# A change to a kernel

A Trainium2 kernel in Tile. Each change is traced through the code before it is run; then its result is given, and at the end why.

## The inputs

From the reference program:

~~~python
D_MODEL = 1024
BATCH = 1
SEQ = 256
DEPTH = 2
D_MIX = D_MODEL
N_ATTN_HEADS = 8
HEAD_DIM = 64
D_ATTN = N_ATTN_HEADS * HEAD_DIM
D_LRU = D_MIX - D_ATTN
N_LRU_BLOCKS = 8
LRU_BLOCK = D_LRU // N_LRU_BLOCKS
CONV_WIDTH = 4
LRU_C = 8.0
DILATED_PATTERNS = ((128, 1), (512, 4), (2048, 16))
N_BUCKETS = 32
MAX_DISTANCE = 2048
D_IN = 3 * D_ATTN + 2 * D_LRU
D_FF_DENSE = 2816
N_EXPERTS = 8
TOP_K = 2
D_FF_EXPERT = 3584
N_DENSE = (DEPTH + 1) // 2
N_MOE = DEPTH // 2
DEEPNORM_ALPHA = (2.0 * DEPTH) ** 0.25
DEEPNORM_BETA = (8.0 * DEPTH) ** -0.25
LN_EPS = 1e-5
RMS_EPS = 1e-6
NEG_INF = -1e30
kernel_name = 'hybrid_rglru_dilated_attn_moe'
f32 = jnp.float32
_drawn_inputs = setup_inputs
def setup_inputs(seed: int = 0) -> dict:
    key = jax.random.key(seed)
    ks = jax.random.split(key, 24)
    nrm = lambda k, shape, scale: jax.random.normal(k, shape, f32) * scale
    a0 = jax.random.uniform(ks[9], (DEPTH, D_LRU), f32, minval=0.9, maxval=0.999)
    s0 = a0 ** (1.0 / LRU_C)
    return {
        'x': nrm(ks[0], (BATCH, SEQ, D_MODEL), 1.0),
        'w_in': nrm(ks[1], (DEPTH, D_MODEL, D_IN), D_MODEL ** -0.5),
        'conv_w': nrm(ks[2], (DEPTH, CONV_WIDTH, 1, D_LRU), CONV_WIDTH ** -0.5),
        'conv_b': nrm(ks[3], (DEPTH, D_LRU), 0.01),
        'w_a': nrm(ks[4], (DEPTH, N_LRU_BLOCKS, LRU_BLOCK, LRU_BLOCK), LRU_BLOCK ** -0.5),
        'b_a': nrm(ks[5], (DEPTH, D_LRU), 0.01),
        'w_x': nrm(ks[6], (DEPTH, N_LRU_BLOCKS, LRU_BLOCK, LRU_BLOCK), LRU_BLOCK ** -0.5),
        'b_x': nrm(ks[7], (DEPTH, D_LRU), 0.01),
        'lru_lambda': jnp.log(s0) - jnp.log1p(-s0),
        'rel_bias': nrm(ks[8], (N_BUCKETS, N_ATTN_HEADS), 0.5),
        'g_attn': 1.0 + nrm(ks[10], (DEPTH, D_ATTN), 0.02),
        'g_lru': 1.0 + nrm(ks[11], (DEPTH, D_LRU), 0.02),
        'w_out': nrm(ks[12], (DEPTH, D_MIX, D_MODEL), D_MIX ** -0.5 * DEEPNORM_BETA),
        'ln1_g': 1.0 + nrm(ks[13], (DEPTH, D_MODEL), 0.02),
        'ln1_b': nrm(ks[14], (DEPTH, D_MODEL), 0.01),
        'ln2_g': 1.0 + nrm(ks[15], (DEPTH, D_MODEL), 0.02),
        'ln2_b': nrm(ks[16], (DEPTH, D_MODEL), 0.01),
        'ffn_w_gate': nrm(ks[17], (N_DENSE, D_MODEL, D_FF_DENSE), D_MODEL ** -0.5),
        'ffn_w_up': nrm(ks[18], (N_DENSE, D_MODEL, D_FF_DENSE), D_MODEL ** -0.5),
        'ffn_w_down': nrm(ks[19], (N_DENSE, D_FF_DENSE, D_MODEL), D_FF_DENSE ** -0.5 * DEEPNORM_BETA),
        'router_w': nrm(ks[20], (N_MOE, D_MODEL, N_EXPERTS), D_MODEL ** -0.5),
        'moe_w_gate': nrm(ks[21], (N_MOE, N_EXPERTS, D_MODEL, D_FF_EXPERT), D_MODEL ** -0.5),
        'moe_w_up': nrm(ks[22], (N_MOE, N_EXPERTS, D_MODEL, D_FF_EXPERT), D_MODEL ** -0.5),
        'moe_w_down': nrm(ks[23], (N_MOE, N_EXPERTS, D_FF_EXPERT, D_MODEL), D_FF_EXPERT ** -0.5 * DEEPNORM_BETA),
    }
def setup_inputs(seed=0):
    import zlib
    import numpy as np
    out = dict(_drawn_inputs(seed))
    spreads = {}
    factors = {'b_a': 22.949, 'b_x': 8.0, 'g_attn': 6.386, 'g_lru': 11.953}
    for name, (base, spread) in spreads.items():
        noise = np.random.default_rng([zlib.crc32(name.encode()), seed]).standard_normal(out[name].shape)
        drawn = base * np.exp(spread * noise) if base else spread * noise
        out[name] = __import__('jax').numpy.asarray(drawn.astype(out[name].dtype))
    for name, factor in factors.items():
        out[name] = (out[name] * factor).astype(out[name].dtype)
    return out
~~~

## The kernel

This version passes the check below. Parts that the changes do not touch are left out, as marked.

~~~python
import math
from contextlib import ExitStack
import concourse.bass as bass
import concourse.tile as tile
from concourse import mybir
from concourse.bass import ds
from concourse._compat import with_exitstack
F32 = mybir.dt.float32
F32R = mybir.dt.float32r
I32 = mybir.dt.int32
AF = mybir.ActivationFunctionType
ALU = mybir.AluOpType
AX = mybir.AxisListType
P = 128
D = 1024
S = 256
H = 8
DA = 512
DIN = 2560
FD = 2816
FE = 3584
E = 8
DEPTH = 2
ALPHA = (2.0 * DEPTH) ** 0.25
LN_EPS = 1e-5
RMS_EPS = 1e-6
GELU_C = math.sqrt(2.0 / math.pi)
KC = D // P
UNSEL = 1024.0
NHI = 4
NM4 = 11
NM2 = 8
NW_BASE = 3
NW_MX = 3
NW_EXTRA = 7
LOOK = 2
class WeightStream:
    def __init__(self, tc, pool, units):
        self.nc = tc.nc
        self.units = units
        self.loaded = 0
        self.n_hi = 0
        self.n_lo = 0
        self.taken = 0
        self.w = {}
        self.hl = {}
        self.owner = {}
        self.free = [(pool, f"w{j}") for j in range(NW_BASE)]
        self.ring = {p: [(pool, f"{p}{j}") for j in range(NHI)] for p in ("hi", "lo")}
        self.first = None
    def add_ring(self, pool, n):
        self.free += [(pool, f"w{j}") for j in range(n)]
        self._fill()
    def shrink_lo(self):
        self.free.append(self.ring["lo"].pop(0))
        self._fill()
    def _tile(self, slot, i, kind, dt):
        return slot[0].tile([P, 2048], dt, name=f"{kind}{i}", tag=slot[1])
    def _split_tile(self, i, kind):
        slot = self.ring[kind].pop(0)
        self.ring[kind].append(slot)
        return self._tile(slot, i, kind, F32R)
    def _fill(self):
        while self.free and self.loaded < len(self.units):
            self._load()
    def _load(self):
        i = self.loaded
        src, dims, scale = self.units[i]
        self.owner[i] = self.free.pop(0)
        w = self._tile(self.owner[i], i, "w", F32)
        v = w.rearrange("p (k n) -> p k n", k=dims[0])
        if i == 0:
            n = dims[0] // 2
            for j in range(2):
                a = slice(j * n, (j + 1) * n)
                self.nc.sync.dma_start(v[:, a, :], src[:, a, :])
                self.first[0](j + 1)
        else:
            self.nc.sync.dma_start(v, src)
        self.w[i] = w
        self.loaded += 1
    def _parts(self, i):
        scale = self.units[i][2]
        m = 2 if i == 0 or scale is not None else 1
        n = 2048 // m
        return [(slice(j * n, (j + 1) * n), scale[j] if scale is not None else None) for j in range(m)]
    def _hi(self):
        i = self.n_hi
        while self.loaded <= i:
            self._load()
        w = self.w[i]
        hi = self._split_tile(i, "hi")
        for a, sc in self._parts(i):
            if sc is None:
                self.nc.scalar.activation(hi[:, a], w[:, a], AF.Copy)
            else:
                self.nc.scalar.activation(hi[:, a], w[:, a], AF.Copy, scale=sc)
            if i == 0:
                self.first[1](0)
        self.hl[i] = [hi]
        self.n_hi += 1
    def _lo(self, engine=None):
        i = self.n_lo
        while self.n_hi <= i:
            self._hi()
        V = engine or self.nc.vector
        w = self.w.pop(i)
        hi = self.hl[i][0]
        lo = self._split_tile(i, "lo")
        for a, sc in self._parts(i):
            if sc is None:
                V.tensor_tensor(out=lo[:, a], in0=w[:, a], in1=hi[:, a].bitcast(F32), op=ALU.subtract)
            else:
                V.scalar_tensor_tensor(lo[:, a], w[:, a], sc, hi[:, a].bitcast(F32),
                                       op0=ALU.mult, op1=ALU.subtract)
            if i == 0:
                self.first[1](1)
        self.hl[i].append(lo)
        self.n_lo += 1
        self.free.append(self.owner.pop(i))
        self._fill()
    def ahead_hi(self, n=LOOK):
        while self.n_hi < min(len(self.units), self.taken + n):
            self._hi()
    def ahead(self, n=LOOK):
        while self.n_lo < min(len(self.units), self.taken + n):
            self._lo()
    def next(self, look=LOOK):
        i = self.taken
        while self.n_lo <= i:
            self._lo()
        self.taken += 1
        self.ahead(look)
        hi, lo = self.hl.pop(i)
        k = self.units[i][1][0]
        return (hi.rearrange("p (k n) -> p k n", k=k), lo.rearrange("p (k n) -> p k n", k=k))
@with_exitstack
def trunk(ctx, tc, x, xT, w_in, w_out, prm, wbd, rb, ohc, cst, ln1_g, ln1_b, ln2_g, ln2_b,
          ffn_w_gate, ffn_w_up, ffn_w_down, router_w, moe_w_gate, moe_w_up, moe_w_down, out):
    nc = tc.nc
    V, A, T, G = nc.vector, nc.scalar, nc.tensor, nc.gpsimd
    base = ctx.enter_context(tc.tile_pool(name="base", bufs=1))
    ps = ctx.enter_context(tc.tile_pool(name="ps", bufs=1, space=bass.MemoryType.PSUM))
    dram = ctx.enter_context(tc.tile_pool(name="dram", bufs=1, space=bass.MemoryType.DRAM))
    ctx.enter_context(tc.manual_schedule())
    cnt = [0]
    def sm(shape=None):
        cnt[0] += 1
        t = ps.tile([P, 512], F32, name=f"sm{cnt[0]}", tag="sm", bufs=4)
        if shape:
            t = t.rearrange("p (a b) -> p a b", a=shape)
        return t
    bank_pool = [None, None]
    def banks():
        if bank_pool[0] is not None:
            bank_pool[0].close()
        cnt[0] += 1
        bank_pool[0] = ExitStack()
        bank_pool[1] = bank_pool[0].enter_context(
            tc.tile_pool(name=f"banks{cnt[0]}", bufs=1, space=bass.MemoryType.PSUM, reuse_waits="tile"))
    def halves():
        cnt[0] += 1
        return [bank_pool[1].tile([P, 512], F32, name=f"acc{cnt[0]}_{i}", tag="acc", bufs=4) for i in range(2)]
    def big(shape=None):
        cnt[0] += 1
        t = bank_pool[1].tile([P, 1024], F32, name=f"big{cnt[0]}", tag="big", bufs=2)
        if shape:
            t = t.rearrange("p (a b) -> p a b", a=shape)
        return t
    def mm(o, l, r, first, last):
        T.matmul(o, l, r, start=first, stop=last)
    units = []
    TS = [slice(0, P), slice(P, S)]
    HS = [slice(0, 512), slice(512, 1024)]
    def kblk(w, c0, n):
        return w[:, c0:c0 + n].rearrange("(k p) e -> p k e", p=P)
    def rblk(w, r0, n):
        return w[r0:r0 + n * P, :].rearrange("(k p) e -> p k e", p=P)
    def prm_col(L, i, c):
        j = L * 72 + i * 4 + c
        return prms[:, j:j + 1]
    def ln_col(L, which, gb, k):
        j = L * 72 + 40 + which * 16 + gb * 8 + k
        return prms[:, j:j + 1]
    def mixer_units(L):
        w = w_in[L]
        for c0 in (1536, 1792, 0, 256, 512, 768, 2048, 2304):
            units.append((kblk(w, c0, 256), (8, 256), None))
        for kh in range(2):
            units.append((w[kh * 512:(kh + 1) * 512, 1024:1536].rearrange("(k p) e -> p k e", p=P), (4, 512), None))
        for c in (4, 6, 0, 2):
            sc = [prm_col(L, 8 + (c + j) // 4, (c + j) % 4) for j in range(2)]
            units.append((rblk(w_out[L], c * P, 2), (2, 1024), sc))
    NB = FE // 512
    blocks = [(e, b) for e in range(E) for b in range(NB)]
# ... lines 196 to 204 left out
        def gu_src(w, e, b, kh):
            return w[0, e, kh * 512:(kh + 1) * 512, b * 512:(b + 1) * 512].rearrange("(k p) f -> p k f", p=P)
# ... lines 207 to 216 left out
    wpool = ctx.enter_context(tc.tile_pool(name="wpool", bufs=1))
    lnp = ctx.enter_context(tc.tile_pool(name="lnp", bufs=1))
    rt = ctx.enter_context(tc.tile_pool(name="rt", bufs=1))
    mx_stack = ExitStack()
    lnq = mx_stack.enter_context(tc.tile_pool(name="lnq", bufs=1))
    prms = lnq.tile([P, 144], F32, name="prms")
    all_units()
    U = WeightStream(tc, wpool, units)
    mxs = ExitStack()
    mxp = mxs.enter_context(tc.tile_pool(name="mxp", bufs=1, side="right"))
    xh = mxp.tile([P, KC, S], F32R, name="xh")
    xl = mxp.tile([P, KC, S], F32R, name="xl")
    ax = base.tile([P, 2, D], F32, name="ax")
    csts = base.tile([P, 384], F32, name="csts")
# ... lines 231 to 233 left out
    tri = mxp.tile([P, P], F32, name="tri")
    trir = base.tile([P, P], F32R, name="trir")
    onesr = base.tile([P, P], F32R, name="onesr")
    ones = base.tile([P, 2], F32, name="ones")
    mhalf = base.tile([P, 1], F32, name="mhalf")
# ... lines 239 to 241 left out
    bias_t = mxp.tile([P, H, S], F32, name="bias_t")
    rw = lnq.tile([P, KC, E], F32, name="rw")
    def row_bcast(v):
        return bass.AP(tensor=v.tensor, offset=v.offset, ap=[[0, P], [1, D]])
    def ln_params(g, b, L):
        tg = lnq.tile([P, D], F32, name=f"lng{cnt[0]}", tag="lng")
        tb = lnq.tile([P, D], F32, name=f"lnb{cnt[0]}", tag="lnb")
        cnt[0] += 1
        nc.sync.dma_start(tg, row_bcast(g[L]))
        nc.sync.dma_start(tb, row_bcast(b[L]))
        return tg, tb
    def rsqrt(o, ms, eps, scale):
        V.tensor_scalar(o, ms, scale, eps, op0=ALU.mult, op1=ALU.add)
        G.tensor_tensor(out=o, in0=o, in1=mhalf, op=ALU.pow)
    class LayerNorm:
        def __init__(self, r, gb, o):
            self.r, self.gb, self.o = r, gb, o
            self.st = lnp.tile([P, 2, 6], F32, name=f"st{cnt[0]}", tag="st", bufs=2)
            self.mv = lnp.tile([P, 2], F32, name=f"mv{cnt[0]}", tag="mv", bufs=2)
            cnt[0] += 1
        def stats(self, hf):
            V.bn_stats(self.st[:, hf, :], self.r[:, HS[hf]])
        def apply(self):
            r, mv = self.r, self.mv
            V.bn_aggr(mv, self.st)
            rsqrt(mv[:, 1:2], mv[:, 1:2], LN_EPS, 1.0)
            for n in HS:
                V.scalar_tensor_tensor(r[:, n], r[:, n], mv[:, 0:1], self.gb[0][:, n],
                                       op0=ALU.subtract, op1=ALU.mult)
            for n in HS:
                V.scalar_tensor_tensor(self.o[:, n], r[:, n], mv[:, 1:2], self.gb[1][:, n],
                                       op0=ALU.mult, op1=ALU.add)
    def transpose_x(y, q, emit):
        p = sm(4)
        for j in range(4):
            k = q * 4 + j
            T.transpose(p[:, j, :], y[:, k * P:(k + 1) * P], ident)
        emit(slice(q * 4, q * 4 + 4), p)
    def run(mms, between={}):
        for i, m in enumerate(mms):
            if i in between:
                between[i]()
            mm(*m)
    xt = [rt.tile([P, D], F32, name=f"xt{t}") for t in range(2)]
    nsp8 = base.tile([P, 2, 4], F32, name="nsp8")
    setup = ExitStack()
    sp_ = setup.enter_context(tc.tile_pool(name="setup", bufs=1, side="right"))
    xTs = sp_.tile([P, KC, S], F32, name="xTs")
    rbs = mxp.tile([33, H], F32, name="rbs")
    ohs = mxp.tile([33, 384], F32, name="ohs")
    vb = mxp.tile([H, 384], F32, name="vb")
    ev = base.tile([P, 2, 4], F32, name="ev")
    zv = base.tile([P, 2, 4], F32, name="zv")
    z2 = base.tile([P, 2, 4], F32, name="z2")
    sr = base.tile([P, 2, 4], F32, name="sr")
    def x_load(j):
        if j < 2:
            a = slice(j * 4, j * 4 + 4)
            nc.sync.dma_start(xTs[:, a, :], xT[:, a, :])
    xs = [0, 0]
    def x_split(part):
        j = xs[part]
        xs[part] += 1
        if j < 2:
            a = slice(j * 4, j * 4 + 4)
            if part == 0:
                A.activation(xh[:, a, :], xTs[:, a, :], AF.Copy)
            else:
                V.tensor_tensor(out=xl[:, a, :], in0=xTs[:, a, :], in1=xh[:, a, :].bitcast(F32), op=ALU.subtract)
    U.first = (x_load, x_split)
# ... lines 312 to 325 left out
        V.tensor_tensor(out=ev, in0=ev, in1=lam, op=ALU.max)
        A.activation(ev, ev, AF.Exp, scale=-1.0)
        V.tensor_scalar(zv, ev, 2.0, None, op0=ALU.add)
        V.reciprocal(z2, zv)
        V.tensor_tensor(out=zv, in0=ev, in1=z2, op=ALU.mult)
        V.tensor_tensor(out=z2, in0=zv, in1=zv, op=ALU.mult)
# ... lines 332 to 335 left out
        V.tensor_tensor(out=sr, in0=sr, in1=zv, op=ALU.mult)
        V.tensor_scalar(ev, lam, -1.0, 0.0, op0=ALU.mult, op1=ALU.max)
        V.tensor_scalar(sr, sr, 2.0, None, op0=ALU.mult)
        V.tensor_tensor(out=sr, in0=sr, in1=ev, op=ALU.add)
        V.tensor_scalar(nsp8, sr, -8.0, None, op0=ALU.mult)
    def bias_setup():
# ... lines 342 to 345 left out
        vd = dram.tile([H, 384], F32, name="vd")
        vr = dram.tile([P, H, 384], F32, name="vr")
# ... lines 348 to 353 left out
    def proj_unit(p, w, o):
        wh, wl = w
        for c in range(2):
            cs = slice(c * P, (c + 1) * P)
            for k in range(KC):
                mm(p[:, c, o], wh[:, k, cs], xh[:, k, o], k == 0, False)
                mm(p[:, c, o], wh[:, k, cs], xl[:, k, o], False, False)
                mm(p[:, c, o], wl[:, k, cs], xh[:, k, o], False, k == KC - 1)
    def project():
        p = sm(2)
        proj_unit(p, U.next(), slice(0, S))
        return p
    def first_projects(prev):
# ... lines 367 to 383 left out
        return res
    def transpose_pair(src):
        p = sm(2)
        for c in range(2):
            for t in range(2):
                T.transpose(p[:, c, TS[t]], src(t, c), ident)
        return p
    def down_mm(acc, first, last, lh, ll, wh, wl):
        for hf in range(2):
            mm(acc[hf], lh, wh[:, HS[hf]], first, False)
            mm(acc[hf], lh, wl[:, HS[hf]], False, False)
        for hf in range(2):
            mm(acc[hf], ll, wh[:, HS[hf]], False, last)
    def mixer(L, pool, prev):
        def mt(shape, name, dt=F32):
            n = math.prod(shape[1:])
            tag = {1024: "m4", 512: "m2"}.get(n, name)
            return pool.tile(shape, dt, name=f"{name}_{L}", tag=tag, bufs={"m4": NM4, "m2": NM2}.get(tag, 1))
# ... lines 402 to 406 left out
        def conv(j, p):
            for c in range(2):
                cc = 2 * j + c
                A.activation(uc[:, cc, :], p[:, c, :], AF.Identity, scale=prm_col(L, 3, cc), bias=prm_col(L, 4, cc))
                for w, sh in ((2, 1), (1, 2), (0, 3)):
                    V.scalar_tensor_tensor(uc[:, cc, sh:], p[:, c, :S - sh], prm_col(L, w, cc), uc[:, cc, sh:],
                                           op0=ALU.mult, op1=ALU.add)
        def project_to(dst, j, scale):
            p = project()
            A.activation(dst[:, 2 * j:2 * j + 2, :], p, AF.Copy, scale=scale)
# ... lines 417 to 448 left out
        V.tensor_tensor(out=rg, in0=av, in1=av, op=ALU.mult)
        V.scalar_tensor_tensor(th, rg, 1.0, th, op0=ALU.add, op1=ALU.mult)
        V.tensor_tensor(out=ig, in0=ig, in1=uc, op=ALU.mult)
        project_to(kT, 1, 1.0)
        A.activation(th, th, AF.Sqrt, scale=-0.25)
        V.tensor_tensor(out=ig, in0=ig, in1=th, op=ALU.mult)
# ... lines 455 to 458 left out
        def project_gate(j):
            p = project()
            o = slice(2 * j, 2 * j + 2)
            A.activation(gt[:, o, :], p, AF.Copy)
            A.activation(tg[:, o, :], p, AF.Square)
        project_gate(0)
# ... lines 465 to 467 left out
        Z = mt([P, 2, H], "Z")
        sc = []
        for par in range(2):
            pr = slice(par * 64, par * 64 + 64)
            s0 = sm(4)
            s1 = big(4)
            for c in range(4):
                mm(s0[:, c, :], qT[pr, c, 0:P], kT[pr, c, 0:P], True, True)
            for c in range(4):
                mm(s1[:, c, :], qT[pr, c, P:S], kT[pr, c, :], True, True)
            sc.append((s0, s1))
        def exps(par):
            for t, Pt in enumerate((P0[par], P1[par])):
                for c in range(4):
                    h = 2 * c + par
                    A.activation(Pt[:, c, :], Pt[:, c, :], AF.Exp, bias=mx[:, t, par, c:c + 1],
                                 accum_out=Z[:, t, h:h + 1])
        for par in range(2):
            s0, s1 = sc[par]
            hs = slice(par * 4, par * 4 + 4)
            V.tensor_tensor(out=P0[par], in0=s0, in1=bias_t[:, hs, P:S], op=ALU.add)
            V.tensor_reduce(out=mx[:, 0, par, :], in_=P0[par], op=ALU.max, axis=AX.X, negate=True)
# ... lines 490 to 497 left out
        V.tensor_scalar(tg, tg, 0.044715, 1.0, op0=ALU.mult, op1=ALU.add)
        V.tensor_tensor(out=tg, in0=tg, in1=gt, op=ALU.mult)
        A.activation(tg, tg, AF.Tanh, scale=GELU_C)
        V.scalar_tensor_tensor(gt, tg, 1.0, gt, op0=ALU.add, op1=ALU.mult)
        V.tensor_tensor(out=gt, in0=gt, in1=uc, op=ALU.mult)
        for kh in range(2):
            wh, wl = U.next(2 - kh)
            for t in range(2):
                for k in range(4):
                    kk = kh * 4 + k
                    mm(pv[t], xh[:, kk, TS[t]], wh[:, k, :], kk == 0, False)
                    mm(pv[t], xh[:, kk, TS[t]], wl[:, k, :], False, False)
                    mm(pv[t], xl[:, kk, TS[t]], wh[:, k, :], False, kk == KC - 1)
        for t in range(2):
            A.activation(vt[:, t, :], pv[t], AF.Copy)
        if L == DEPTH - 1:
            mxs.close()
            U.add_ring(moe_stack.enter_context(tc.tile_pool(name="wr", bufs=1, side="right",
                                                            reuse_waits="tile")), NW_MX)
        Lh = mt([P, 4, S], "Lh", F32R)
        Ll = mt([P, 4, S], "Ll", F32R)
        rl = mt([P, 2], "rl")
        ra = mt([P, 2], "ra")
        PTa = [mt([P, 2, 4, P], f"PTa{par}") for par in range(2)]
        PTb = [mt([P, 4, P], f"PTb{par}") for par in range(2)]
        A.activation(Lh, gt, AF.Copy)
        V.tensor_tensor(out=Ll, in0=gt, in1=Lh.bitcast(F32), op=ALU.subtract)
        for par in range(2):
            pa = big(8)
# ... lines 527 to 531 left out
            for c in range(4):
                T.transpose(pb[:, c, :], P1[par][:, c, P:S], ident)
            A.activation(PTa[par].rearrange("p j c q -> p (j c) q"), pa, AF.Copy)
            V.tensor_copy(PTb[par], pb)
        A.activation(tg, gt, AF.Square)
        V.reciprocal(Z, Z)
        r = [ax[:, t, :] for t in range(2)]
        pl = [None, None]
        def out_l(u):
            wh, wl = U.next(2)
            for t in range(2):
                if u == 0:
                    pl[t] = big(2)
                p = pl[t]
                for j in range(2):
                    c = 2 * u + j
                    down_mm((p[:, 0, :], p[:, 1, :]), c == 0, c == 3, Lh[:, c, TS[t]], Ll[:, c, TS[t]],
                            wh[:, j, :], wl[:, j, :])
        def out_r(t):
            V.scalar_tensor_tensor(r[t], pl[t].rearrange("p a b -> p (a b)"), rl[:, t:t + 1], r[t],
                                   op0=ALU.mult, op1=ALU.add)
        if L == 0:
            V.tensor_scalar(ax, ax, ALPHA, None, op0=ALU.mult)
        U.ahead(2)
        out_l(0)
# ... lines 557 to 565 left out
        O = mt([P, 2, H, 64], "O")
# ... lines 567 to 595 left out
        def mms(t, hf):
            p = pas[t][hf] = sm()
            n = HS[hf]
            m = []
            for c in range(4):
                wh, wl = wA[c // 2]
                m.append((p, Ah[:, c, TS[t]], wh[:, c % 2, n], c == 0, False))
                m.append((p, Ah[:, c, TS[t]], wl[:, c % 2, n], False, False))
            for c in range(4):
                m.append((p, Al[:, c, TS[t]], wA[c // 2][0][:, c % 2, n], False, c == 3))
            return m
        def add(t, hf):
            n = HS[hf]
            V.scalar_tensor_tensor(r[t][:, n], pas[t][hf], ra[:, t:t + 1], r[t][:, n], op0=ALU.mult, op1=ALU.add)
        return mms, add, gb
    def dense(pool, prev):
        nfp = FD // 256
        def split(src):
            hhl = pool.tile([P, 2, 2, S], F32R, name=f"hhl{cnt[0]}", tag="m4", bufs=NM4)
            cnt[0] += 1
            A.activation(hhl[:, 0], src, AF.Copy)
            V.tensor_tensor(out=hhl[:, 1], in0=src, in1=hhl[:, 0].bitcast(F32), op=ALU.subtract)
            return hhl
        def glu(pg, pu):
            sg = pool.tile([P, 2, S], F32, name=f"sg{cnt[0]}", tag="m2", bufs=NM2)
            A.activation(sg, pg, AF.Silu)
            V.tensor_tensor(out=sg, in0=sg, in1=pu, op=ALU.mult)
            return split(sg)
        def down(fp, t, w, hhl):
            for j in range(2):
                down_mm(acc[t], fp == 0 and j == 0, fp == nfp - 1 and j == 1,
                        hhl[:, 0, j, TS[t]], hhl[:, 1, j, TS[t]], w[0][:, j, :], w[1][:, j, :])
        px = first_projects(prev)
        banks()
        gb = ln_params(ln2_g, ln2_b, 0)
        acc = [halves(), halves()]
        sg = pool.tile([P, 2, S], F32, name="sgx", tag="m2", bufs=NM2)
        for t in range(2):
            A.activation(sg[:, t, :], px[t][:, 0, :], AF.Silu)
            V.tensor_tensor(out=sg[:, t, :], in0=sg[:, t, :], in1=px[t][:, 1, :], op=ALU.mult)
        for fp in range(1, nfp):
            pg = project()
            if fp == 1:
                hprev = split(transpose_pair(lambda t, c: sg[:, t, c * P:(c + 1) * P]))
            pu = project()
            if fp == nfp - 1:
                U.ahead(3)
            hcur = glu(pg, pu)
            if fp < nfp - 1:
                w = U.next()
                for t in range(2):
                    down(fp - 1, t, w, hprev)
            hprev, hold = hcur, hprev
        U._lo(G)
        w = [U.next(1), U.next(0)]
        hh = [hold, hprev]
        def mms(t, hf):
            n = HS[hf]
            m = []
            for c in range(4):
                h, (wh, wl) = hh[c // 2], w[c // 2]
                m.append((acc[t][hf], h[:, 0, c % 2, TS[t]], wh[:, c % 2, n], False, False))
                m.append((acc[t][hf], h[:, 0, c % 2, TS[t]], wl[:, c % 2, n], False, False))
                m.append((acc[t][hf], h[:, 1, c % 2, TS[t]], wh[:, c % 2, n], False, c == 3))
            return m
        def add(t, hf):
            n = HS[hf]
            V.tensor_tensor(out=ax[:, t, n], in0=ax[:, t, n], in1=acc[t][hf], op=ALU.add)
        return mms, add, gb
    setup.close()
    moe_stack = ExitStack()
    mpool = mx_stack.enter_context(tc.tile_pool(name="mpool", bufs=1))
    def x_emit(t):
        def emit(a, p):
            h = xh[:, a, TS[t]]
            A.activation(h, p, AF.Copy)
            V.tensor_tensor(out=xl[:, a, TS[t]], in0=p, in1=h.bitcast(F32), op=ALU.subtract)
        return emit
    def scaled(t):
        A.activation(ax[:, t, :], xt[t], AF.Copy, scale=ALPHA)
    def boundary(f):
        mms, add, gb = f
        ln = [LayerNorm(ax[:, t, :], gb, xt[t]) for t in range(2)]
        for hf in range(2):
            run(mms(0, hf))
            add(0, hf)
            ln[0].stats(hf)
        ln[0].apply()
        run(mms(1, 0))
        add(1, 0)
        ln[1].stats(0)
        run(mms(1, 1), {8: lambda: transpose_x(xt[0], 0, x_emit(0)), 11: lambda: transpose_x(xt[0], 1, x_emit(0))})
        U.ahead_hi(3)
        scaled(0)
        add(1, 1)
        ln[1].stats(1)
        ln[1].apply()
        def rest():
            U.ahead(2)
            scaled(1)
        return [lambda: transpose_x(xt[1], 0, x_emit(1)), lambda: transpose_x(xt[1], 1, x_emit(1)), rest]
    f = mixer(0, mpool, None)
    f = dense(mpool, f)
    f = mixer(1, mpool, f)
    xf = [mpool.tile([P, 4, S], F32, name=f"xf{q}", tag="m4", bufs=NM4) for q in range(2)]
    def xf_emit(t):
        def emit(a, p):
            A.activation(xf[a.start // 4][:, :, TS[t]], p, AF.Copy)
        return emit
    mms, add, gb = f
    ln = [LayerNorm(ax[:, t, :], gb, xt[t]) for t in range(2)]
    for t in range(2):
        for hf in range(2):
            run(mms(t, hf))
            add(t, hf)
            ln[t].stats(hf)
        ln[t].apply()
    plg = sm()
    for t in range(2):
        for q in range(2):
            transpose_x(xt[t], q, xf_emit(t))
        for k in range(KC):
            mm(plg[:, t * E:(t + 1) * E], xf[k // 4][:, k % 4, TS[t]], rw[:, k, :], k == 0, k == KC - 1)
        scaled(t)
        if t == 0:
            U._hi()
    U.ahead_hi(4)
    mx_stack.close()
    banks()
    ep = moe_stack.enter_context(tc.tile_pool(name="ep", bufs=1, reuse_waits="tile"))
    wx = moe_stack.enter_context(tc.tile_pool(name="wx", bufs=1, side="right", reuse_waits="tile"))
    U.add_ring(wx, NW_EXTRA)
    for i in range(2):
        U._lo(G)
    lg = rt.tile([P, 2, E], F32, name="lg")
    cmp = ep.tile([P, 2, E, 2, E], F32, name="cmp", tag="oht")
    rank = rt.tile([P, 2, E], F32, name="rank")
    sel = rt.tile([P, 2, E], F32R, name="sel")
    pr = rt.tile([P, 2, E], F32, name="pr")
    pos = rt.tile([P, 2, E], F32, name="pos")
    mxl = rt.tile([P, 2], F32, name="mxl")
    zs = rt.tile([P, 2], F32, name="zs")
    cntf = rt.tile([P, 1], F32, name="cntf")
    cnti = rt.tile([1, 1], I32, name="cnti")
# ... lines 740 to 742 left out
    V.tensor_tensor(out=cmp[:, :, :, 0, :], in0=lj, in1=le, op=ALU.is_equal)
    V.tensor_tensor(out=cmp[:, :, :, 0, :], in0=cmp[:, :, :, 0, :], in1=jmask, op=ALU.mult)
    V.tensor_tensor(out=cmp[:, :, :, 1, :], in0=lj, in1=le, op=ALU.is_gt)
    V.tensor_reduce(out=rank, in_=cmp.rearrange("p t e a j -> p t e (a j)"), op=ALU.add, axis=AX.X)
    V.tensor_scalar(sel, rank, 1.5, None, op0=ALU.is_lt)
# ... lines 748 to 752 left out
    def one_hot(pool, posc, name):
        oh = pool.tile([P, 2, P], F32, name=name, tag="oh")
        for t in range(2):
            V.tensor_scalar(oh[:, t, :], iota, posc(t), None, op0=ALU.is_equal)
        return oh
    def gather(oh, dst):
        for q in range(2):
            p = sm(4)
            for j in range(4):
                k = q * 4 + j
                for t in range(2):
                    mm(p[:, j, :], xt[t][:, k * P:(k + 1) * P], oh[:, t, :], t == 0, t == 1)
            dst(q, p)
    def transposed_one_hot(pool, oh, name):
        p = sm()
        for t in range(2):
            T.transpose(p[:, t * P:(t + 1) * P], oh[:, t, :], ident)
        oht = pool.tile([P, 2, P], F32R, name=name, tag="oht")
        V.tensor_copy(oht, p[:, 0:2 * P].rearrange("p (t n) -> p t n", t=2))
        return oht
    def y_split(pool, a, name):
        y = [pool.tile([P, 512], F32R, name=f"{name}{i}", tag=f"y{i}") for i in range(2)]
        A.activation(y[0], a, AF.Copy)
        V.tensor_tensor(out=y[1], in0=a, in1=y[0].bitcast(F32), op=ALU.subtract)
        return y
    def combine(oht, y, hf, prc):
        for t in range(2):
            p = sm()
            mm(p, oht[:, t, :], y[0], True, False)
            mm(p, oht[:, t, :], y[1], False, True)
            V.scalar_tensor_tensor(ax[:, t, HS[hf]], p, prc(t), ax[:, t, HS[hf]], op0=ALU.mult, op1=ALU.add)
    st = {}
    ohe = {}
    def expert_one_hot(e):
        ohe[e] = one_hot(ep, lambda t: pos[:, t, e:e + 1], f"oh{e}")
    def start_expert(e):
        gh = ep.tile([P, KC, P], F32R, name=f"gh{e}", tag="gh")
        gl = ep.tile([P, KC, P], F32R, name=f"gl{e}", tag="gl")
        def dst(q, p):
            a = slice(q * 4, q * 4 + 4)
            A.activation(gh[:, a, :], p, AF.Copy)
            V.tensor_tensor(out=gl[:, a, :], in0=p, in1=gh[:, a, :].bitcast(F32), op=ALU.subtract)
        gather(ohe[e], dst)
        st[e] = (gh, gl)
    def moe_project(gh, gl, between=None):
        p = sm()
        for kh in range(2):
            wh, wl = U.next()
            if kh == 1 and between is not None:
                between()
            for k in range(4):
                kk = kh * 4 + k
                mm(p, gh[:, kk, :], wh[:, k, :], kk == 0, False)
                mm(p, gh[:, kk, :], wl[:, k, :], False, False)
                mm(p, gl[:, kk, :], wh[:, k, :], False, kk == KC - 1)
        return p
    acc = {}
    def transpose_block(e, b, h):
        p = sm(4)
        for j in range(4):
            T.transpose(p[:, j, :], h[:, j * P:(j + 1) * P], ident)
        hh = ep.tile([P, 4, P], F32R, name=f"hh{e}_{b}", tag="hh")
        hl = ep.tile([P, 4, P], F32R, name=f"hl{e}_{b}", tag="hl")
        A.activation(hh, p, AF.Copy)
        V.tensor_tensor(out=hl, in0=p, in1=hh.bitcast(F32), op=ALU.subtract)
        return hh, hl
    def down_block(e, b, h, hh, hl):
        if b == 0:
            acc[e] = halves()
        a = acc[e]
        for u in range(2):
            wh, wl = U.next()
            for j in range(2):
                c = u * 2 + j
                first = b == 0 and c == 0
                last = b == NB - 1 and c == 3
                for hf in range(2):
                    n = slice(hf * 512, (hf + 1) * 512)
                    mm(a[hf], hh[:, c, :], wh[:, j, n], first, False)
                    mm(a[hf], hh[:, c, :], wl[:, j, n], False, False)
                for hf in range(2):
                    n = slice(hf * 512, (hf + 1) * 512)
                    mm(a[hf], hl[:, c, :], wh[:, j, n], False, last)
    def finish_expert(e):
        oht = transposed_one_hot(ep, ohe[e], f"oht{e}")
        for hf in range(2):
            y = y_split(ep, acc[e][hf], f"y{e}_{hf}_")
            yield
            combine(oht, y, hf, lambda t: pr[:, t, e:e + 1])
    expert_one_hot(0)
    V.tensor_reduce(out=mxl, in_=lg, op=ALU.max, axis=AX.X, negate=True)
    for t in range(2):
        A.activation(pr[:, t, :], lg[:, t, :], AF.Exp, bias=mxl[:, t:t + 1])
    A.activation(zs, mxl, AF.Silu)
    U.ahead(4)
# ... lines 848 to 851 left out
    V.tensor_reduce(out=cntf, in_=pc[:, 0:E], op=ALU.max, axis=AX.X)
    V.tensor_copy(cnti, cntf[0:1, 0:1])
    V.tensor_tensor(out=pr, in0=pr, in1=selv, op=ALU.mult)
    V.tensor_reduce(out=zs, in_=pr, op=ALU.add, axis=AX.X)
    V.reciprocal(zs, zs)
    V.tensor_tensor(out=pr, in0=pr, in1=zs[:, :, None].to_broadcast([P, 2, E]), op=ALU.mult)
    pend = None
    for e, b in blocks:
        gh, gl = st[e]
        hhl = []
        pg = moe_project(gh, gl, None if pend is None else lambda: hhl.extend(transpose_block(*pend)))
        h = ep.tile([P, 512], F32, name=f"h{e}_{b}", tag="h")
        A.activation(h, pg, AF.Silu)
        if b == 1 and e > 0:
            next(fin)
        pu = moe_project(gh, gl)
        V.tensor_tensor(out=h, in0=h, in1=pu, op=ALU.mult)
        if b == NB - 1 and e + 1 < E:
            start_expert(e + 1)
            expert_one_hot(e)
        if pend is not None:
            down_block(*pend, *hhl)
            if b == 1 and e > 0:
                next(fin, None)
            if b == 0:
                fin = finish_expert(e - 1)
                next(fin)
        if b == 2:
            expert_one_hot(min(e + 1, E - 1))
        pend = (e, b, h)
    down_block(*pend, *transpose_block(*pend))
    gbt = wpool.tile([P, 2, D], F32, name="gb2", tag="w0")
    nc.sync.dma_start(gbt[:, 0, :], row_bcast(ln2_g[1]))
    nc.sync.dma_start(gbt[:, 1, :], row_bcast(ln2_b[1]))
    gb2 = (gbt[:, 0, :], gbt[:, 1, :])
    for _ in finish_expert(E - 1):
        pass
    moe_stack.close()
    mc = nc.values_load(cnti[0:1, 0:1], min_val=0, max_val=S)
    with tc.If(mc > P):
        with tc.For_i(0, E, 1) as e:
            with tc.tile_pool(name="ov", bufs=1) as ov, tc.tile_pool(name="ow", bufs=2) as ow:
                pc = ov.tile([P, 2], F32, name="pc")
                wc = ov.tile([P, 2], F32, name="wc")
                for src, dst in ((pos, pc), (pr, wc)):
                    V.tensor_copy(dst[:, :, None], src[:, :, ds(e, 1)])
                V.tensor_scalar(pc, pc, -float(P), None, op0=ALU.add)
                oh = one_hot(ov, lambda t: pc[:, t:t + 1], "oho")
                gx = ov.tile([P, KC, P], F32, name="gx")
                def dst(q, p):
                    A.activation(gx[:, q * 4:q * 4 + 4, :], p, AF.Copy)
                gather(oh, dst)
                oacc = halves()
                for b in range(NB):
                    pgu = []
                    for w in (moe_w_gate, moe_w_up):
                        p = sm()
                        for kh in range(2):
                            wt = ow.tile([P, 4, 512], F32, name=f"wo{cnt[0]}", tag="wo")
                            nc.sync.dma_start(wt, w[0, ds(e, 1), kh * 512:(kh + 1) * 512, b * 512:(b + 1) * 512]
                                              .rearrange("o (k p) f -> p (o k) f", p=P))
                            for k in range(4):
                                kk = kh * 4 + k
                                mm(p, gx[:, kk, :], wt[:, k, :], kk == 0, kk == KC - 1)
                        pgu.append(p)
                    h = ov.tile([P, 512], F32, name=f"ho{b}", tag="ho")
# ... lines 918 to 922 left out
                    hT = ov.tile([P, 4, P], F32, name=f"hT{b}", tag="hT")
                    A.activation(hT, p, AF.Copy)
                    for u in range(2):
                        wt = ow.tile([P, 2, D], F32, name=f"wd{b}_{u}", tag="wo")
                        r0 = b * 512 + u * 256
                        nc.sync.dma_start(wt, moe_w_down[0, ds(e, 1), r0:r0 + 256, :]
                                          .rearrange("o (k p) d -> p (o k) d", p=P))
                        for j in range(2):
                            c = u * 2 + j
                            for hf in range(2):
                                mm(oacc[hf], hT[:, c, :], wt[:, j, hf * 512:(hf + 1) * 512],
                                   b == 0 and c == 0, b == NB - 1 and c == 3)
                oht = transposed_one_hot(ov, oh, "ohto")
                for hf in range(2):
                    combine(oht, y_split(ov, oacc[hf], f"yo{hf}_"), hf, lambda t: wc[:, t:t + 1])
    for t in range(2):
        ln = LayerNorm(ax[:, t, :], gb2, xt[t])
        for hf in range(2):
            ln.stats(hf)
        ln.apply()
        nc.sync.dma_start(out[t * P:(t + 1) * P, :], xt[t])
    bank_pool[0].close()
_NAMES = ["x", "xT", "w_in", "w_out", "prm", "wbd", "rb", "ohc", "cst", "ln1_g", "ln1_b", "ln2_g", "ln2_b",
          "ffn_w_gate", "ffn_w_up", "ffn_w_down", "router_w", "moe_w_gate", "moe_w_up", "moe_w_down"]
def _layout(i):
    import numpy as np
    f = np.float32
    a = {k: np.ascontiguousarray(v) for k, v in i.items()}
    r = {k: a[k] for k in _NAMES if k in a}
    x = a["x"].reshape(S, D)
    r["x"] = x
    r["xT"] = np.ascontiguousarray(x.T.reshape(KC, P, S).transpose(1, 0, 2))
    def cols(v):
        return v.reshape(-1, 4, P).transpose(2, 0, 1).reshape(P, -1)
    prm = []
    for L in range(DEPTH):
        prm.append(cols(np.concatenate([a["conv_w"][L, :, 0], a["conv_b"][L][None], a["b_a"][L][None],
                                        a["b_x"][L][None], a["lru_lambda"][L][None], a["g_attn"][L][None],
                                        a["g_lru"][L][None]])))
        prm += [a[n][L].reshape(KC, P).T for n in ("ln1_g", "ln1_b", "ln2_g", "ln2_b")]
    r["prm"] = np.ascontiguousarray(np.concatenate(prm, axis=1))
    wbd = np.zeros((DEPTH, P, 2, 4, P), f)
    for g, n in enumerate(("w_a", "w_x")):
        for c in range(4):
            for s in range(2):
                o = slice(s * 64, s * 64 + 64)
                wbd[:, o, g, c, o] = a[n][:, 2 * c + s]
    r["wbd"] = wbd
# ... lines 971 to 988 left out
    cst[:, 256:384] = np.tile((np.arange(8)[None] < np.arange(8)[:, None]).reshape(1, 64), 2)
    r["cst"] = cst
    return r
def kernel(**inputs):
# ... lines 993 to 998 left out
    for name in _NAMES:
        v = data[name]
        arrays[f"in_{name}_dram"] = v
        args.append(nc.dram_tensor(f"in_{name}_dram", v.shape, mybir.dt.from_np(v.dtype), kind="ExternalInput").ap())
    args.append(nc.dram_tensor("out_0_dram", (S, D), F32, kind="ExternalOutput").ap())
# ... lines 1004 to 1008 left out
~~~

## The check

Each version is built for the chip and then run in the instruction-level simulator with its race detector on. The run must end, and the outputs must be finite and agree with the reference within bounds. A version can fail by a data race, a semaphore race, a deadlock, NaN or inf, wrong values, a read of memory that it has not written, or a refusal by the build. The simulator fills memory that was never written with NaN and refuses most reads of bytes that still belong to an earlier tile. Tile gives a tile its slot at its first write; tiles of one tag take their slots in the order in which the code first writes them, while other ready work may be reordered; a deadlock over slots is found when the kernel is built.

## Change 1, to the kernel above

~~~diff
--- before.py
+++ after.py
@@ -55,7 +55,8 @@
         self.free.append(self.ring["lo"].pop(0))
         self._fill()
     def _tile(self, slot, i, kind, dt):
-        return slot[0].tile([P, 2048], dt, name=f"{kind}{i}", tag=slot[1])
+        k, n = self.units[i][1]
+        return slot[0].tile([P, k, n], dt, name=f"{kind}{i}", tag=slot[1])
     def _split_tile(self, i, kind):
         slot = self.ring[kind].pop(0)
         self.ring[kind].append(slot)
@@ -68,22 +69,26 @@
         src, dims, scale = self.units[i]
         self.owner[i] = self.free.pop(0)
         w = self._tile(self.owner[i], i, "w", F32)
-        v = w.rearrange("p (k n) -> p k n", k=dims[0])
-        if i == 0:
-            n = dims[0] // 2
-            for j in range(2):
-                a = slice(j * n, (j + 1) * n)
-                self.nc.sync.dma_start(v[:, a, :], src[:, a, :])
-                self.first[0](j + 1)
-        else:
-            self.nc.sync.dma_start(v, src)
         self.w[i] = w
         self.loaded += 1
+        if i == 0:
+            for j, (a, _) in enumerate(self._parts(i)):
+                self.nc.sync.dma_start(w[a], src[a])
+                self.first[0](j + 1)
+        elif i == len(self.units) - 1:
+            for a, _ in self._parts(i):
+                self.nc.sync.dma_start(w[a], src[a])
+        else:
+            self.nc.sync.dma_start(w, src)
     def _parts(self, i):
-        scale = self.units[i][2]
-        m = 2 if i == 0 or scale is not None else 1
-        n = 2048 // m
-        return [(slice(j * n, (j + 1) * n), scale[j] if scale is not None else None) for j in range(m)]
+        _, (k, n), scale = self.units[i]
+        if scale is not None:
+            return [((slice(None), slice(j, j + 1)), scale[j]) for j in range(2)]
+        if i == 0:
+            return [((slice(None), slice(j * k // 2, (j + 1) * k // 2)), None) for j in range(2)]
+        if i == len(self.units) - 1:
+            return [((slice(None), slice(None), slice(j * n // 2, (j + 1) * n // 2)), None) for j in range(2)]
+        return [((slice(None),), None)]
     def _hi(self):
         i = self.n_hi
         while self.loaded <= i:
@@ -92,9 +97,9 @@
         hi = self._split_tile(i, "hi")
         for a, sc in self._parts(i):
             if sc is None:
-                self.nc.scalar.activation(hi[:, a], w[:, a], AF.Copy)
+                self.nc.scalar.activation(hi[a], w[a], AF.Copy)
             else:
-                self.nc.scalar.activation(hi[:, a], w[:, a], AF.Copy, scale=sc)
+                self.nc.scalar.activation(hi[a], w[a], AF.Copy, scale=sc)
             if i == 0:
                 self.first[1](0)
         self.hl[i] = [hi]
@@ -109,9 +114,9 @@
         lo = self._split_tile(i, "lo")
         for a, sc in self._parts(i):
             if sc is None:
-                V.tensor_tensor(out=lo[:, a], in0=w[:, a], in1=hi[:, a].bitcast(F32), op=ALU.subtract)
+                V.tensor_tensor(out=lo[a], in0=w[a], in1=hi[a].bitcast(F32), op=ALU.subtract)
             else:
-                V.scalar_tensor_tensor(lo[:, a], w[:, a], sc, hi[:, a].bitcast(F32),
+                V.scalar_tensor_tensor(lo[a], w[a], sc, hi[a].bitcast(F32),
                                        op0=ALU.mult, op1=ALU.subtract)
             if i == 0:
                 self.first[1](1)
@@ -131,9 +136,7 @@
             self._lo()
         self.taken += 1
         self.ahead(look)
-        hi, lo = self.hl.pop(i)
-        k = self.units[i][1][0]
-        return (hi.rearrange("p (k n) -> p k n", k=k), lo.rearrange("p (k n) -> p k n", k=k))
+        return self.hl.pop(i)
 @with_exitstack
 def trunk(ctx, tc, x, xT, w_in, w_out, prm, wbd, rb, ohc, cst, ln1_g, ln1_b, ln2_g, ln2_b,
           ffn_w_gate, ffn_w_up, ffn_w_down, router_w, moe_w_gate, moe_w_up, moe_w_down, out):
@@ -512,7 +515,7 @@
             A.activation(vt[:, t, :], pv[t], AF.Copy)
         if L == DEPTH - 1:
             mxs.close()
-            U.add_ring(moe_stack.enter_context(tc.tile_pool(name="wr", bufs=1, side="right",
+            U.add_ring(ring_stack.enter_context(tc.tile_pool(name="wr", bufs=1, side="right",
                                                             reuse_waits="tile")), NW_MX)
         Lh = mt([P, 4, S], "Lh", F32R)
         Ll = mt([P, 4, S], "Ll", F32R)
@@ -664,6 +667,7 @@
         return mms, add, gb
     setup.close()
     moe_stack = ExitStack()
+    ring_stack = ExitStack()
     mpool = mx_stack.enter_context(tc.tile_pool(name="mpool", bufs=1))
     def x_emit(t):
         def emit(a, p):
@@ -723,7 +727,7 @@
     mx_stack.close()
     banks()
     ep = moe_stack.enter_context(tc.tile_pool(name="ep", bufs=1, reuse_waits="tile"))
-    wx = moe_stack.enter_context(tc.tile_pool(name="wx", bufs=1, side="right", reuse_waits="tile"))
+    wx = ring_stack.enter_context(tc.tile_pool(name="wx", bufs=1, side="right", reuse_waits="tile"))
     U.add_ring(wx, NW_EXTRA)
     for i in range(2):
         U._lo(G)
@@ -770,8 +774,8 @@
         oht = pool.tile([P, 2, P], F32R, name=name, tag="oht")
         V.tensor_copy(oht, p[:, 0:2 * P].rearrange("p (t n) -> p t n", t=2))
         return oht
-    def y_split(pool, a, name):
-        y = [pool.tile([P, 512], F32R, name=f"{name}{i}", tag=f"y{i}") for i in range(2)]
+    def y_split(pool, a, name, tags=("y0", "y1")):
+        y = [pool.tile([P, 512], F32R, name=f"{name}{i}", tag=tags[i]) for i in range(2)]
         A.activation(y[0], a, AF.Copy)
         V.tensor_tensor(out=y[1], in0=a, in1=y[0].bitcast(F32), op=ALU.subtract)
         return y
@@ -811,28 +815,32 @@
         p = sm(4)
         for j in range(4):
             T.transpose(p[:, j, :], h[:, j * P:(j + 1) * P], ident)
-        hh = ep.tile([P, 4, P], F32R, name=f"hh{e}_{b}", tag="hh")
-        hl = ep.tile([P, 4, P], F32R, name=f"hl{e}_{b}", tag="hl")
+        if (e, b) == blocks[-1]:
+            hh, hl = [ep.tile([P, KC, P], F32R, name=f"{n}x", tag=n)[:, 0:4, :] for n in ("gh", "gl")]
+        else:
+            hh, hl = [ep.tile([P, 4, P], F32R, name=f"{n}{e}_{b}", tag=n) for n in ("hh", "hl")]
         A.activation(hh, p, AF.Copy)
         V.tensor_tensor(out=hl, in0=p, in1=hh.bitcast(F32), op=ALU.subtract)
         return hh, hl
-    def down_block(e, b, h, hh, hl):
+    def down_block(e, b, h, hh, hl, between=None):
         if b == 0:
             acc[e] = halves()
         a = acc[e]
         for u in range(2):
             wh, wl = U.next()
-            for j in range(2):
-                c = u * 2 + j
-                first = b == 0 and c == 0
-                last = b == NB - 1 and c == 3
-                for hf in range(2):
-                    n = slice(hf * 512, (hf + 1) * 512)
-                    mm(a[hf], hh[:, c, :], wh[:, j, n], first, False)
-                    mm(a[hf], hh[:, c, :], wl[:, j, n], False, False)
-                for hf in range(2):
-                    n = slice(hf * 512, (hf + 1) * 512)
-                    mm(a[hf], hl[:, c, :], wh[:, j, n], False, last)
+            if u == 1 and between is not None:
+                between()
+            split = (e, b, u) == (E - 1, NB - 1, 1)
+            for hfs in ((0,), (1,)) if split else ((0, 1),):
+                for j in range(2):
+                    c = u * 2 + j
+                    first = b == 0 and c == 0
+                    last = b == NB - 1 and c == 3
+                    for hf in hfs:
+                        mm(a[hf], hh[:, c, :], wh[:, j, HS[hf]], first, False)
+                        mm(a[hf], hh[:, c, :], wl[:, j, HS[hf]], False, False)
+                    for hf in hfs:
+                        mm(a[hf], hl[:, c, :], wh[:, j, HS[hf]], False, last)
     def finish_expert(e):
         oht = transposed_one_hot(ep, ohe[e], f"oht{e}")
         for hf in range(2):
@@ -862,6 +870,8 @@
         pg = moe_project(gh, gl, None if pend is None else lambda: hhl.extend(transpose_block(*pend)))
         h = ep.tile([P, 512], F32, name=f"h{e}_{b}", tag="h")
         A.activation(h, pg, AF.Silu)
+        if e == 0 and b == 0:
+            U.shrink_lo()
         if b == 1 and e > 0:
             next(fin)
         pu = moe_project(gh, gl)
@@ -870,7 +880,11 @@
             start_expert(e + 1)
             expert_one_hot(e)
         if pend is not None:
-            down_block(*pend, *hhl)
+            tail = []
+            if (e, b) == blocks[-1]:
+                down_block(*pend, *hhl, lambda: tail.extend(transpose_block(e, b, h)))
+            else:
+                down_block(*pend, *hhl)
             if b == 1 and e > 0:
                 next(fin, None)
             if b == 0:
@@ -879,14 +893,12 @@
         if b == 2:
             expert_one_hot(min(e + 1, E - 1))
         pend = (e, b, h)
-    down_block(*pend, *transpose_block(*pend))
-    gbt = wpool.tile([P, 2, D], F32, name="gb2", tag="w0")
+    gbt = wpool.tile([P, 2, D], F32, name="gb2", tag=next(tag for pool, tag in U.free if pool is wpool))
     nc.sync.dma_start(gbt[:, 0, :], row_bcast(ln2_g[1]))
     nc.sync.dma_start(gbt[:, 1, :], row_bcast(ln2_b[1]))
-    gb2 = (gbt[:, 0, :], gbt[:, 1, :])
-    for _ in finish_expert(E - 1):
-        pass
-    moe_stack.close()
+    oht = transposed_one_hot(ep, ohe[E - 1], f"oht{E - 1}")
+    down_block(*pend, *tail)
+    ring_stack.close()
     mc = nc.values_load(cnti[0:1, 0:1], min_val=0, max_val=S)
     with tc.If(mc > P):
         with tc.For_i(0, E, 1) as e:
@@ -935,12 +947,17 @@
                 oht = transposed_one_hot(ov, oh, "ohto")
                 for hf in range(2):
                     combine(oht, y_split(ov, oacc[hf], f"yo{hf}_"), hf, lambda t: wc[:, t:t + 1])
+    gb2 = (gbt[:, 0, :], gbt[:, 1, :])
+    ln = [LayerNorm(ax[:, t, :], gb2, xt[t]) for t in range(2)]
+    for hf in range(2):
+        y = y_split(ep, acc[E - 1][hf], f"y{E - 1}_{hf}_", (("y0", "y1"), ("hh", "hl"))[hf])
+        combine(oht, y, hf, lambda t: pr[:, t, E - 1:E])
+        for t in range(2):
+            ln[t].stats(hf)
     for t in range(2):
-        ln = LayerNorm(ax[:, t, :], gb2, xt[t])
-        for hf in range(2):
-            ln.stats(hf)
-        ln.apply()
+        ln[t].apply()
         nc.sync.dma_start(out[t * P:(t + 1) * P, :], xt[t])
+    moe_stack.close()
     bank_pool[0].close()
 _NAMES = ["x", "xT", "w_in", "w_out", "prm", "wbd", "rb", "ohc", "cst", "ln1_g", "ln1_b", "ln2_g", "ln2_b",
           "ffn_w_gate", "ffn_w_up", "ffn_w_down", "router_w", "moe_w_gate", "moe_w_up", "moe_w_down"]
~~~

### Trace

1. Hunks, in order.
   - `_tile` now makes `[P, k, n]` from the unit's dims; still 2048 words.
   - `_load` registers the tile first, then issues DMA whole or in parts; the last unit is halved by columns.
   - `_parts` returns index tuples; `_hi` and `_lo` index with them; `next` returns tiles without rearranging.
   - Pools `wr` and `wx` move to a new `ring_stack`; `ep` stays in `moe_stack`.
   - `y_split` takes tags. The last `transpose_block` uses tags `gh`/`gl`.
   - `down_block` gains `between` and a split order for the last half.
   - `shrink_lo` is called in block (0,0). The last block's transposes move into the previous `down_block`.
   - `gbt` takes a tag out of `U.free`. `oht` for expert 7 is made before the last `down_block`.
   - `ring_stack.close()` comes before the overflow branch. Expert 7's combine, the statistics and `moe_stack.close()` come after it.

2. Do the new parts cover the same bytes? Unit 0 is (8, 256): the slices are k 0:4 and 4:8, 1024 words each, as the old flat halves were. A scaled unit is (2, 1024): `slice(j, j+1)` is row j with `scale[j]`, the old flat half j. A plain unit gets `(slice(None),)`, the whole tile. For the last unit, `down_block` uses `wh[:, j, HS[hf]]` with j in 0..1, so n is 1024 and the halves are 0:512 and 512:1024. Hi and lo use the same tuples, and the DMA uses them too or loads the whole tile, so every byte is written before its read. `self.first[0](j + 1)` still follows the DMA of half j.

3. Does `shrink_lo` take a slot still needed? `U.ahead(4)` with taken = T gives n_lo of at least T+4. The two `next` calls in the first gate `moe_project` move taken to T+2, and `ahead(2)` asks for no more than T+4. With four ring slots the popped one is the oldest, unit T's lo, whose matmuls are already issued; the weight DMA waits for their release. Afterwards `next` on unit i prepares lo i+2, and three slots put that on unit i-1, whose matmuls come earlier in the code in both `moe_project` and `down_block`. No cycle arises. Lines 848 to 851 are left out, so any other ring call there is not judged.

4. Last block, (7, 6), since NB = 3584/512 = 7. `pend` is (7, 5), with its `hh`/`hl` made inside the gate projection. `V.tensor_tensor(out=h, in0=h, in1=pu, ...)` precedes `down_block(*pend, *hhl, lambda: ...)`, so `between` transposes a finished h. The new `gh`/`gl` tiles reuse the slots of expert 7's gathered input, whose last readers are the matmuls of `pu`, already issued. Only rows 0:4 are written, and only c = 0..3 is read. The slots clear without a cycle.

5. Split matmul order. For u = 1, hf = 0 does c = 2 then c = 3, then hf = 1 does the same. `first` is false throughout, because b = 6. The two accumulators are separate 512-word tiles, so each keeps its own accumulation group in its own 2 KiB bank. `last` falls on `hl` at c = 3 for each half. The sums match.

6. `gbt`. Before the final `down_block`, taken is N-2 and `ahead(2)` has brought n_lo to N. All owners are therefore back in `U.free`, including wpool's three base tags and the released lo slot, so the generator finds one. That tile is [P, 2, 1024], 8 KiB, the slot's size. No later unit loads into it.

7. Pools. `ring_stack.close()` ends `wx`, then `wr`, both on the right side; `ep` on the left remains open. The overflow pools `ov` and `ow` need roughly 30 KiB, against 80 KiB just freed by ten 8 KiB slots. Space is no concern.

8. Operands that cross the overflow branch. `acc[E - 1]` holds two of four `acc` slots and `oacc` needs the other two; expert 6's pair was last read in block (7, 1). `pr`, `pos`, `ax` and `gbt` are in open pools. `y0`/`y1` were last used for expert 6, and `hh`/`hl` for block (7, 5), so the final `y_split` tiles have free slots. Which tile does the name `oht` hold when the final `combine(oht, y, hf, ...)` runs?

9. Before the branch, `oht = transposed_one_hot(ep, ohe[E - 1], f"oht{E - 1}")` binds the expert 7 tile. Inside the branch stands the unchanged line `oht = transposed_one_hot(ov, oh, "ohto")`. The `with tc.If` and `with tc.For_i` bodies are not functions: Python traces them once, whatever mc is at run time, and they share the scope of `trunk`. After the branch `oht` is therefore the `ov` tile `ohto`. Formerly the expert's `oht` was local to the generator `finish_expert`, and its combine ended before the branch, so the shared name did no harm.

10. What the final combine then reads. `mm(p, oht[:, t, :], y[0], True, False)` takes its stationary operand from `ohto`. Pool `ov` closed at the end of its `with`, so the tile is released. Its only writer, `V.tensor_copy(oht, ...)`, sits under `mc > P`. With 256 tokens, top 2 of 8 experts, the mean load is 64, so a count above 128 is improbable and the body is likely skipped. Those bytes then hold what an earlier SBUF owner left, or nothing. The ep one-hot is written and never read.

11. Remaining places. `ln` makes two `st` and two `mv` tiles, bufs = 2. For each hf, `combine` updates both t before `stats(hf)`, and each `apply` comes after both halves. `mm` on F32R stationary and moving operands is unchanged in type. `ring_stack` is bound before any `mixer` call. These hold.

12. Weighing. The rebinding of `oht` is certain at trace time on every schedule. The first visible failure should be the matmul reading a closed pool's tile whose bytes were not written for it. A builder objection to the released tile, or plain wrong values if the bytes are readable, are the alternatives; the Trainium skill does not say how the builder treats such a use. The forecast is a read of memory not written or holding another tile's data.

Verdict before the run: it reads memory that it has not written, or goes out of bounds (chance of passing: 4 in 100).

### Result

The version deadlocked.

~~~text
DeadlockException: Deadlock detected!
  line 1021, in kernel: with tile.TileContext(nc) as tc:
~~~

## Trying a fix

Steps 9 and 10 found it. The `DeadlockException` at line 1021, on the `TileContext`, fits a cycle: `ohto` belongs to closed `ov`, whose release must await the final `combine`, placed after the branch. Expert 7's one-hot needs its own name; the loop then keeps `oht`.

~~~diff
--- before.py
+++ after.py
@@ -897,5 +897,5 @@
     nc.sync.dma_start(gbt[:, 0, :], row_bcast(ln2_g[1]))
     nc.sync.dma_start(gbt[:, 1, :], row_bcast(ln2_b[1]))
-    oht = transposed_one_hot(ep, ohe[E - 1], f"oht{E - 1}")
+    oht_last = transposed_one_hot(ep, ohe[E - 1], f"oht{E - 1}")
     down_block(*pend, *tail)
     ring_stack.close()
@@ -952,5 +952,5 @@
     for hf in range(2):
         y = y_split(ep, acc[E - 1][hf], f"y{E - 1}_{hf}_", (("y0", "y1"), ("hh", "hl"))[hf])
-        combine(oht, y, hf, lambda t: pr[:, t, E - 1:E])
+        combine(oht_last, y, hf, lambda t: pr[:, t, E - 1:E])
         for t in range(2):
             ln[t].stats(hf)
~~~

The final matmuls now read the tile of the open pool `ep`, and every reader of `ohto` lies inside the loop, so its release can come before the branch ends. No tile or byte is added. `acc` needs two slots for expert 7 and two for `oacc`, exactly its four. The remaining risk is a second fault that the build never reached: the shortened lo ring beside left-out lines 848 to 851, or tiles held across the branch. A pass is likely. Chance of passing: 88 in 100.

The patched version passed the check.

The run confirms that the two `oht_last` lines end the deadlock and that the values agree; on a chip the patched version was not run. The patch cures the fault and gives up nothing of the change. Which wait closed the cycle is not shown. The `mc > P` body was likely skipped, so its values rest on the code. No run tested the `shrink_lo` hunk alone. No other printed line needs the same mend.

## Why change 1 failed

A tile's release waits for all its accessors, as Tile's rule for releases has it, and a `with` body opens no Python scope. Tile also schedules an `If` block as one unit, so a release due inside it likely cannot wait for a matmul placed after it. Before change 1, expert 7's `oht` was local to `finish_expert`, which ended before the branch.

On a chip. The build stops while the instructions are being ordered, so no program exists and nothing reaches a chip.

The trace in hindsight. Steps 8 and 9 found the real cause, the rebinding of `oht`. Step 10 went wrong: "Pool `ov` closed at the end of its `with`, so the tile is released." That was assumed. A release waits for every accessor, and step 10 had just named a new one, `mm(p, oht[:, t, :], y[0], True, False)`, beyond the close and beyond the `If`.

The check's text says that a deadlock over slots is found when the kernel is built. Step 10 reasoned instead about bytes at run time and about a branch probably skipped, which matters only once a program exists.

Step 12 built its forecast on step 10, and it was wrong: no matmul ran to read anything. It listed a builder objection as an alternative but did not name a deadlock. The patched version passed with only the name changed, so the slots and pools weighed in steps 3, 6 and 7 did not bring about the deadlock.

To carry over. When code is moved out of a generator or function past a `with` block that assigns the same name, check which tile the name holds at the later use. If that tile's pool closes inside the block, follow its release, which waits for every accessor, before reasoning about the bytes read.
